# A change to a kernel

A Trainium2 kernel in raw Bass. Each change is traced through the code before it is run; then its result is given, and at the end why.

## The inputs

From the reference program:

~~~python
D_MODEL = 1024
BATCH = 1
SEQ = 512
DEPTH = 2
GRID_W = 64
CTX_LEN = 256
N_EVEN = (DEPTH + 1) // 2
N_ODD = DEPTH // 2
FOURIER_GROUPS = 4
FOURIER_DIM = 128
FOURIER_WIDTH = FOURIER_GROUPS * FOURIER_DIM
NA_HEADS = 8
NA_HEAD_DIM = 64
NA_WIDTH = NA_HEADS * NA_HEAD_DIM
NA_KH_MAX = 8
NA_KW = 16
AB_IN = FOURIER_WIDTH + 3 * NA_WIDTH
AB_OUT = FOURIER_WIDTH + NA_WIDTH
DIFF_HEADS = 8
DIFF_HEAD_DIM = 64
DIFF_V_DIM = 2 * DIFF_HEAD_DIM
DIFF_QK_WIDTH = DIFF_HEADS * 2 * DIFF_HEAD_DIM
DIFF_V_WIDTH = DIFF_HEADS * DIFF_V_DIM
ROPE_THETA = 10000.0
Q_BLOCK = 128
MLP_HIDDEN = 4 * D_MODEL
NORM_EPS = 1e-6
SUBLN_EPS = 1e-5
NEG_INF = -1e30
kernel_name = 'hybrid_fourier_natten_diffattn_dit'
_drawn_inputs = setup_inputs
def setup_inputs(seed: int = 0) -> dict:
    key = jax.random.key(seed)
    ks = jax.random.split(key, 22)
    D = D_MODEL
    def nrm(k, shape, scale):
        return jax.random.normal(k, shape, jnp.float32) * scale
    return {
        'x': nrm(ks[0], (BATCH, SEQ, D), 1.0),
        'c': nrm(ks[1], (BATCH, D), 1.0),
        'ctx': nrm(ks[2], (BATCH, CTX_LEN, D), 1.0),
        'c_ctx': nrm(ks[3], (D,), 1.0),
        'w_mod': nrm(ks[4], (DEPTH, D, 6 * D), 0.5 * D ** -0.5),
        'b_mod': nrm(ks[5], (DEPTH, 6 * D), 0.02),
        'norm_mix_g': 1.0 + nrm(ks[6], (DEPTH, D), 0.02),
        'norm_mlp_g': 1.0 + nrm(ks[7], (DEPTH, D), 0.02),
        'w_mlp_in': nrm(ks[8], (DEPTH, D, MLP_HIDDEN), D ** -0.5),
        'w_mlp_out': nrm(ks[9], (DEPTH, MLP_HIDDEN, D), MLP_HIDDEN ** -0.5),
        'w_in_ab': nrm(ks[10], (N_EVEN, D, AB_IN), D ** -0.5),
        'w_out_ab': nrm(ks[11], (N_EVEN, AB_OUT, D), AB_OUT ** -0.5),
        'na_rpb': nrm(ks[12], (N_EVEN, NA_HEADS, 2 * NA_KH_MAX - 1, 2 * NA_KW - 1), 0.1),
        'w_qkv_diff': nrm(ks[13], (N_ODD, D, 2 * DIFF_QK_WIDTH + DIFF_V_WIDTH), D ** -0.5),
        'w_out_diff': nrm(ks[14], (N_ODD, DIFF_V_WIDTH, D), DIFF_V_WIDTH ** -0.5),
        'diff_lq1': nrm(ks[15], (N_ODD, DIFF_HEAD_DIM), 0.1),
        'diff_lk1': nrm(ks[16], (N_ODD, DIFF_HEAD_DIM), 0.1),
        'diff_lq2': nrm(ks[17], (N_ODD, DIFF_HEAD_DIM), 0.1),
        'diff_lk2': nrm(ks[18], (N_ODD, DIFF_HEAD_DIM), 0.1),
        'diff_subln_g': 1.0 + nrm(ks[19], (N_ODD, DIFF_V_DIM), 0.02),
        'final_norm_g': 1.0 + nrm(ks[20], (D,), 0.02),
    }
def setup_inputs(seed=0):
    import zlib
    import numpy as np
    out = dict(_drawn_inputs(seed))
    spreads = {}
    factors = {'norm_mix_g': 8.0,
     'norm_mlp_g': 4.524,
     'na_rpb': 8.0,
     'diff_lq1': 6.785,
     'diff_lk1': 8.0,
     'diff_lq2': 7.208,
     'diff_lk2': 200.0,
     'diff_subln_g': 200.0,
     'final_norm_g': 25.963}
    for name, (base, spread) in spreads.items():
        noise = np.random.default_rng([zlib.crc32(name.encode()), seed]).standard_normal(out[name].shape)
        drawn = base * np.exp(spread * noise) if base else spread * noise
        out[name] = jnp.asarray(drawn.astype(out[name].dtype))
    for name, factor in factors.items():
        out[name] = (out[name] * factor).astype(out[name].dtype)
    return out
~~~

## The kernel

This version passes the check below. Parts that the changes do not touch are left out, as marked.

~~~python
from contextlib import ExitStack, contextmanager
import numpy as np
import concourse.bass as bass
from concourse import mybir
F32 = mybir.dt.float32
F32R = mybir.dt.float32r
ALU = mybir.AluOpType
ACT = mybir.ActivationFunctionType
AX = mybir.AxisListType
P = 128
D = 1024
KT = D // P
LAT, CTX = 512, 256
TOK = LAT + CTX
NT = TOK // P
ROWS, COLS = 8, 64
HEADS, HD = 8, 64
HID_BLOCKS = 4
EPS, SUB_EPS = 1e-6, 1e-5
# ... lines 20 to 27 left out
SLOTS = 4
# ... lines 29 to 31 left out
PE_MODS = 12
RING = 4
# ... lines 34 to 41 left out
class Steps:
    def __init__(self, eng, sem):
        self.eng, self.sem, self.n = eng, sem, 0
    def wait(self, ins):
        ins.then_inc(self.sem, 1)
        self.n = self.n + 1
        self.eng.wait_ge(self.sem, self.n)
# ... lines 49 to 55 left out
def build(nc, t):
    ctx = ExitStack()
    with ctx:
        base = 16512
        def at(name, shape, dt, offset):
            return nc.alloc_sbuf_tensor_at(name, shape, dt, offset=offset)
        size = lambda *shape: int(np.prod(shape)) * 4
        x_at = base
        a_at = x_at + size(TOK, KT)
# ... lines 65 to 68 left out
        rest = con_at + 5632
# ... lines 70 to 79 left out
        def const(name, shape, dt=F32):
            o = c_off[0]
            c_off[0] += (size(*shape[1:]) + 31) // 32 * 32
            assert c_off[0] <= rest
            return at(name, shape, dt, o)
        ident = const("ident", [P, P])
# ... lines 86 to 92 left out
        eps_c = const("eps_c", [P, 2])
        stat = const("stat", [P, 64])
# ... lines 95 to 100 left out
        subg = const("subg", [P, 2])
        ctmp = at("ctmp", [P, KT, 2], F32, mod_at)
        mod_ring = at("mod_ring", [P, RING, 512], F32, mod_at)
        mod_acc = at("mod_acc", [P, 2, 512], F32, mod_at + size(RING, 512))
# ... lines 105 to 141 left out
        j_at = a_at
        o0_hi = at("o0_hi", [P, 4, TOK], F32R, a_at + size(8, TOK))
        o0_lo = at("o0_lo", [P, 4, TOK], F32R, a_at + size(12, TOK))
# ... lines 145 to 152 left out
        q_hi = [at(f"q_hi{i}", [P, TOK], F32R, qk_at[i]) for i in range(HPAIRS)]
        k_hi = [at(f"k_hi{i}", [P, TOK], F32R, qk_at[i] + size(TOK)) for i in range(HPAIRS)]
        last_at = j_at + 3 * size(2, TOK)
        q_lo = [at(f"q_lo{i}", [P, TOK], F32R, x_at + size(i, TOK) if i < 3 else last_at) for i in range(HPAIRS)]
        k_lo = [at(f"k_lo{i}", [P, TOK], F32R, x_at + size(4 + i, TOK) if i < 3 else last_at + size(TOK))
                for i in range(HPAIRS)]
        assert last_at + size(2, TOK) <= a_at + size(8, TOK)
        group_sum = const("group_sum", [P, 2])
        mask = const("mask", [P, 3, 32])
        q1 = at("q1", [P, HEADS, LAT], F32, rest)
        k1 = at("k1", [P, HEADS, TOK], F32, rest + size(HEADS, LAT))
        v1 = at("v1", [P, NT, D], F32, rest + size(HEADS, LAT + TOK))
        cs_at = rest + size(HEADS, LAT + TOK) + size(NT, D)
        cosb = at("cosb", [P, LAT], F32, cs_at)
        sinb = at("sinb", [P, LAT], F32, cs_at + size(LAT))
        rt = at("rt", [P, 3, LAT], F32, cs_at + size(2, LAT))
        pair_at = [a_at, a_at + size(2, LAT + TOK)]
# ... lines 170 to 173 left out
        turn_at = a_at + size(4, LAT + TOK)
        aturn = [at(f"aturn{p}", [P, NT, 256], F32, turn_at + p * size(NT, 256)) for p in range(2)]
        o_raw = at("o_raw", [P, HEADS, LAT], F32, turn_at + 2 * size(NT, 256))
        assert turn_at + 2 * size(NT, 256) + size(HEADS, LAT) <= raw_at
        aprob = at("aprob", [P, 3, 2, TOK], F32, cs_at)
        l_at = cs_at + size(6, TOK)
        l_first = at("l_first", [P, 4 * HEADS], F32, l_at)
        l_eps = at("l_eps", [P, 4 * HEADS], F32, l_at + size(4 * HEADS))
        assert l_at + size(8 * HEADS) <= 229360
# ... lines 183 to 195 stand in the diff
            return ctx.enter_context(nc.semaphore(name))
        cond_in = sem("cond_in")
        consts_in = sem("consts_in")
# ... lines 199 to 201 left out
        oneh_in = sem("oneh_in")
# ... lines 203 to 209 left out
        mod_done = sem("mod_done")
        exp_c = sem("exp_c")
        cact_ok = sem("cact_ok")
        group_ok = sem("group_ok")
# ... lines 214 to 243 left out
        qk_out = sem("qk_out")
# ... lines 245 to 248 left out
        u_lo_s = sem("u_lo_s")
# ... lines 250 to 280 left out
        kl1 = sem("kl1")
        leps_ok = sem("leps_ok")
# ... lines 283 to 293 left out
        sub_mm = sem("sub_mm")
        sub_sqrt = sem("sub_sqrt")
        sub_rec = sem("sub_rec")
        sub_bc = sem("sub_bc")
        sub_t = sem("sub_t")
        sub_hi = sem("sub_hi")
# ... lines 300 to 317 left out
        def mod_banks(m):
            return (m, 2 + m) if m < 2 else (4, 5)
# ... lines 320 to 341 left out
        both = ((0, 0, LAT), (1, LAT, CTX))
# ... lines 343 to 368 left out
        def _(sp):
# ... lines 370 to 409 left out
            for u in range(FIRST["out0"]):
                load_unit(u + SLOTS, u % SLOTS)
                if u == FIRST["v0"]:
                    sp.wait_ge(unit_done, FIRST["v0"])
                    sp.wait_ge(mod_done, PE_MODS)
# ... lines 415 to 438 left out
            def mlp_loads(layer, b, mod, last=False):
                for i in range(16):
                    u = FIRST[f"mlp{layer}"] + i
                    load_unit(u + SLOTS + 16 * b, u % SLOTS)
                    if mod and i in MOD_AT[last]:
                        j, ks = MOD_AT[last][i]
# ... lines 445 to 450 left out
            sp.wait_ge(mod_done, 24)
            sp.dma_start(cosb[:], t["cos"]).then_inc(table_in, 16)
            sp.dma_start(sinb[:], t["sin"]).then_inc(table_in, 16)
            for u in range(FIRST["k1"], FIRST["out1"]):
# ... lines 455 to 462 stand in the diff
                mlp_loads(1, b, False)
            for i in range(16 - SLOTS):
                u = FIRST["mlp1"] + i
# ... lines 466 to 477 left out
        def _(pool):
# ... lines 479 to 488 left out
            def norm(i, nxt):
                if i:
                    low(nxt + AHEAD, (nxt + AHEAD) % SLOTS, 4)
                tok = part(i, 1)[3]
                for k in range(KT):
# ... lines 494 to 498 left out
                    nc.gpsimd.tensor_tensor(h_lo[:, k, tok], tmp_b[:, k % 2, tok], h_hi[:, k, tok].bitcast(F32),
                                            op=ALU.subtract).then_inc(h_made, 1)
# ... lines 501 to 521 left out
            def bias_low(hp, v):
                for i in range(2):
                    pool.wait_ge(bh_made, 6 * hp + 2 * v + i + 1)
                    nc.gpsimd.tensor_tensor(bias_lo[:, hp % 2, i, v], bias[:, hp % 2, i, v], bias_hi[i][v][:].bitcast(F32),
                                            op=ALU.subtract).then_inc(bl_made, 1)
            def heads_low(hp):
# ... lines 528 to 530 left out
                nc.gpsimd.tensor_tensor(q_lo[hp][:], q0[:, hp], q_hi[hp][:].bitcast(F32), op=ALU.subtract).then_inc(ql_made, 1)
                pool.wait_ge(kh_made, hp + 1)
                nc.gpsimd.tensor_tensor(k_lo[hp][:], k0[:, hp], k_hi[hp][:].bitcast(F32), op=ALU.subtract).then_inc(kl_made, 1)
            def out_low(j):
                hp, sl = j // 3, slice(256 * (j % 3), 256 * (j % 3) + 256)
                pool.wait_ge(oh_made, j + 1)
                nc.gpsimd.tensor_tensor(o0_lo[:, hp, sl], o0_raw[j % 2][:], o0_hi[:, hp, sl].bitcast(F32),
                                        op=ALU.subtract).then_inc(ol_made, 1)
# ... lines 539 to 573 left out
            def keys_low1(h):
# ... lines 575 to 578 left out
                ins.then_inc(kl1, 1)
# ... lines 580 to 617 left out
        def _(act):
# ... lines 619 to 637 left out
            def squares_part(i, m, j):
                x, _, cols, tok = part(i, j)
# ... lines 640 to 653 left out
            def h_high(i, j, k):
                _, v, _, tok = part(i, j)
# ... lines 656 to 687 left out
            def last_tail():
# ... lines 689 to 691 left out
                for m in range(4, KT):
                    squares_part(4, m, 1)
                    if m > 4:
                        nc.scalar.activation(x_gain[:, m - 5], xl[:, m, 256:LAT], ACT.Copy,
                                             scale=gains[:, 4, m:m + 1]).then_inc(gain_made, 1)
                norm_root(4, 1)
                act.wait_ge(norm_rows, 10)
                nc.scalar.activation(rows_last[:], ps[:, 7, 0:256], ACT.Copy).then_inc(rows_copied, 1)
# ... lines 700 to 729 left out
            nc.scalar.activation(ctmp[:], cond[:], ACT.Exp, scale=-1.0).then_inc(exp_c, 1)
            def half_rows(m):
# ... lines 732 to 735 left out
                nc.scalar.activation(mod_acc[:, m % 2], ps[:, bank], ACT.Copy).then_inc(half_out, 1)
# ... lines 737 to 765 left out
            for i in range(4):
# ... lines 767 to 770 left out
                for bank, c0, n in both if i < 3 else even:
                    ins = nc.scalar.activation(f_hi[:, i, c0:c0 + n], ps[:, 2 * f_pair(i) + bank, 0:n], ACT.Copy)
# ... lines 773 to 776 left out
            nc.scalar.activation(dft_hi[:], dft_raw[:], ACT.Copy).then_inc(dft_hi_s, 1)
            for name, dst, scale in (("q0", q0, -1.0 / 8), ("k0", k0, 1.0)):
                for i in range(4):
# ... lines 780 to 782 left out
                    for bank, c0, n in even:
                        ins = nc.scalar.activation(dst[:, i, c0:c0 + n], ps[:, 2 * (u % 2) + bank, 0:n],
                                                   ACT.Copy, scale=scale)
                    ins.then_inc(qk_out, 1)
# ... lines 787 to 792 stand in the diff
                                     ps[:, V_BANK[n % 6]], ACT.Copy).then_inc(u_hi_s, 1)
            for i in range(5):
                high_u(FIRST["dft"] + i + AHEAD)
            for g in range(4):
                act.wait_ge(unit_done, FIRST["dft"] + 4)
                nc.scalar.activation(y_hi[:, g, 0:LAT], ps[:, g], ACT.Copy).then_inc(y_hi_s, 1)
            for g in range(2):
                act.wait_ge(unit_done, FIRST["dft"] + 5)
                nc.scalar.activation(y_hi[:, 2 * g:2 * g + 2, LAT:TOK],
                                     ps[:, 6 + g].rearrange("p (g c) -> p g c", g=2), ACT.Copy).then_inc(y_hi_s, 1)
            for i in range(2):
                high_u(FIRST["v0"] + i + AHEAD)
            def queries_high(hp):
                if hp == 1:
                    act.wait_ge(unit_done, FIRST["out0"])
                nc.scalar.activation(q_hi[hp][:], q0[:, hp], ACT.Copy).then_inc(qh_made, 1)
            def keys_high(hp):
                nc.scalar.activation(k_hi[hp][:], k0[:, hp], ACT.Copy).then_inc(kh_made, 1)
            def bias_high(hp, v):
# ... lines 812 to 814 left out
                for i in range(2):
                    nc.scalar.activation(bias_hi[i][v][:], bias[:, hp % 2, i, v], ACT.Copy).then_inc(bh_made, 1)
            def exps0(g, i):
# ... lines 818 to 821 left out
                nc.scalar.activation(prob0[:, c, 0:w], ps[:, c, 0:w], ACT.Exp, scale=-1.0, bias=stat[:, c:c + 1],
                                     accum_out=stat[:, 4 + c:5 + c]).then_inc(e_made, 1)
            def spread_rows(j):
# ... lines 825 to 827 left out
                nc.scalar.activation(o0_raw[j % 2][:], ps[:, 6 + j % 2, 256:512], ACT.Copy).then_inc(rows_out, 1)
            def out_high(j):
                act.wait_ge(od_made, j + 1)
                nc.scalar.activation(o0_hi[:, j // 3, 256 * (j % 3):256 * (j % 3) + 256], o0_raw[j % 2][:],
                                     ACT.Copy).then_inc(oh_made, 1)
            act.wait_ge(mod_done, PE_MODS)
            nc.scalar.activation(ident_r[:], ident[:], ACT.Copy).then_inc(ident_ok, 1)
# ... lines 835 to 842 left out
            for n in range(NT):
                nc.scalar.activation(v0[:, n], ps[:, V0_BANK[n]], ACT.Copy).then_inc(v0_out, 1)
            for g in range(NTILES + 5):
                hp, t_ = g // NT, g % NT
# ... lines 847 to 870 left out
            for i in range(16):
# ... lines 872 to 874 left out
                if i < 8:
                    act.wait_ge(unit_done, u + 1)
                    nc.scalar.activation(k1[:, i, LAT:TOK], ps[:, 2 * (i % 3) + 1, 0:CTX], ACT.Copy).then_inc(kc_out, 1)
            def keys_high1(h):
                nc.scalar.activation(akh[h % 2][:], k1[:, h], ACT.Copy).then_inc(kh1, 1)
            for j in range(2):
                for i in range(4 - j):
                    high_u(FIRST["v1"] + 4 * j + i + AHEAD)
                if j == 0:
                    act.wait_ge(rope_done, 1)
                    act.wait_ge(unit_done, FIRST["v1"] + 4)
                    for n in range(NT):
                        nc.scalar.activation(v1[:, n, 0:512], ps[:, V1_BANK[0][n]], ACT.Copy).then_inc(v1_out, 1)
# ... lines 888 to 892 left out
            for n in range(0, NT, 2):
                act.wait_ge(v1_full, n + 1)
                nc.scalar.activation(v1[:, n, 512:D], ps[:, V1_BANK[1][n]], ACT.Copy).then_inc(v1_out, 1)
            def turned1(n, j):
                m = n // 2
                act.wait_ge(tr1, 2 * n + j + 1)
                if n % 2 == 0 and j == 0 and m >= 2:
                    act.wait_ge(pv1, m - 1)
                nc.scalar.activation(aturn[m % 2][:, 3 * j:3 * j + 3, P * (n % 2):P * (n % 2) + P],
                                     turn_ps.rearrange("p (c q) -> p c q", c=3), ACT.Copy).then_inc(th1, 1)
            def out_copy(m):
                act.wait_ge(pv1, m + 1)
                nc.scalar.activation(o_raw[:, m // 2, 256 * (m % 2):256 * (m % 2) + 256], out_ps,
                                     ACT.Copy).then_inc(o1, 1)
            def exps(n, i):
                act.wait_ge(m1, 2 * n + 2)
                if n >= 3 and i == 0:
                    act.wait_ge(tr1, 2 * n - 4)
                c = 16 + 2 * (n % 2) + i
                total = stat[:, 22 + n % 3:23 + n % 3] if i else l_first[:, n:n + 1]
# ... lines 913 to 938 stand in the diff
                if i < 4:
                    squares(3, i)
            tail(3, FIRST["mlp1"])
            mlp(1)
        @block.vector
        def _(dve):
            st = Steps(dve, dsteps)
            V = nc.vector
            tt = V.tensor_tensor
            def mod_step(k, target, vs):
                dve.wait_ge(mod_in[k % RING], target)
                w = mod_ring[:, k % RING]
                for v in range(vs):
                    if k == 0:
                        ins = V.tensor_scalar(mod_acc[:, v], w, cact[:, 0, v:v + 1], None, ALU.mult)
                    else:
                        dve.wait_ge(dsteps, st.n + 1 - vs)
# ... lines 956 to 959 left out
                dve.wait_ge(dsteps, st.n)
                dve.sem_inc(mod_used, 1)
                if k == KT - 1:
                    st.wait(V.tensor_copy(acc_hi[:, 0:vs], mod_acc[:, 0:vs]))
                    tt(acc_lo[:, 0:vs], mod_acc[:, 0:vs], acc_hi[:, 0:vs].bitcast(F32), op=ALU.subtract).then_inc(mod_summed, 1)
            def early_steps(m, ks):
                acc = early_acc[m % 2]
                for k in ks:
                    dve.wait_ge(big_in[2][k // 4], mod_slot(m)[1])
                    for v in range(2):
                        if k == 0:
                            ins = V.tensor_scalar(acc[:, v], mod_w[2][:, k], cact[:, 0, v:v + 1], None, ALU.mult)
                        else:
                            dve.wait_ge(dsteps, st.n - 1)
# ... lines 974 to 977 left out
                    if k % 4 == 3:
                        dve.wait_ge(dsteps, st.n)
                        dve.sem_inc(early_used, 1)
            def early_split(m):
                st.wait(V.tensor_copy(acc_hi[:], early_acc[m % 2][:]))
                tt(early_lo[m % 2][:], early_acc[m % 2][:], acc_hi[:].bitcast(F32), op=ALU.subtract).then_inc(mod_summed, 1)
            def extract(b, j, vs, m=None):
# ... lines 985 to 997 left out
                dve.wait_ge(dsteps, st.n)
                st.wait(V.tensor_reduce(modr[:, 0:vs], acc[:, 0:vs], AX.X, ALU.add))
# ... lines 1000 to 1002 left out
                ins.then_inc(mod_done, 1)
            def scales(i, halves=(0, 1)):
                m = 12 * (i // 2) + 2 * (1 + 3 * (i % 2))
                vs = 2 if i < 3 else 1
                for a in halves:
                    dve.wait_ge(mod_done, (2 + 2 * a, PE_MODS, 24, 24)[i])
                    st.wait(V.scalar_tensor_tensor(out=gs[:, i, 0:vs, 4 * a:4 * a + 4], in0=mods[:, m + a, 0:vs, :], scalar=1.0,
                                                   in1=gains[:, i, 4 * a:4 * a + 4].unsqueeze(1).broadcast_to([P, vs, 4]),
                                                   op0=ALU.add, op1=ALU.mult))
            def sum_squares(i, m):
# ... lines 1013 to 1016 left out
                else:
                    dve.wait_ge(sq_summed, WHOLE[i] + m)
                    tt(ssum[:, 0:n], ssum[:, 0:n], tmp_b[:, m % 2, 0:n], op=ALU.add).then_inc(sq_summed, 1)
            def sum_part(i, m, j):
                tok = part(i, j)[3]
# ... lines 1022 to 1025 left out
                tt(ssum[:, tok], ssum[:, tok], tmp_b[:, m % 2, tok], op=ALU.add).then_inc(sqp_summed[j], 1)
            def norm_root(i, j):
                c0, c1 = part(i, j)[3].start // P, part(i, j)[3].stop // P
                dve.wait_ge(norm_sqrt, 2 * i + j + 1)
                st.wait(V.reciprocal(stat[:, 48 + c0:48 + c1], stat[:, 40 + c0:40 + c1]))
# ... lines 1031 to 1033 left out
            def add_part(i, m, j):
# ... lines 1035 to 1042 left out
                V.scalar_tensor_tensor(out=x[:, m, cols], in0=ps[:, 2 * (u % 2) + j, 0:width(cols)],
                                       scalar=gate((i - 1) // 2, 2 if i % 2 else 5, v, m), in1=x[:, m, cols],
                                       op0=ALU.mult, op1=ALU.add).then_inc(x_added if j else first_added, 1)
            def t_part(i, j, k):
                x, v, cols, tok = part(i, j)
# ... lines 1048 to 1051 left out
                V.scalar_tensor_tensor(out=tmp_a[:, k % 2, tok], in0=x[:, k, cols], scalar=gs[:, i, v, k:k + 1],
                                       in1=ps[:, 6 + j, 0:width(cols)], op0=ALU.mult, op1=ALU.mult).then_inc(t_made, 1)
            def h_low(i, k):
                _, v, _, tok = part(i, 0)
# ... lines 1056 to 1058 left out
                V.scalar_tensor_tensor(out=h_lo[:, k, tok], in0=tmp_a[:, k % 2, tok], scalar=gate(i // 2, 3 * (i % 2), v, k),
                                       in1=h_hi[:, k, tok].bitcast(F32), op0=ALU.add, op1=ALU.subtract).then_inc(h_made, 1)
# ... lines 1061 to 1112 left out
            def result(j, k):
                cols = part(4, j)[2]
                V.scalar_tensor_tensor(out=out_t[:, k, cols], in0=xl[:, k, cols], scalar=gains[:, 4, k:k + 1],
                                       in1=ps[:, 6 + j, 0:width(cols)], op0=ALU.mult, op1=ALU.mult).then_inc(out_made, 1)
# ... lines 1117 to 1145 left out
            def hidden(layer, b, i):
# ... lines 1147 to 1154 left out
                st.wait(V.tensor_copy(hid_hi[:, i, 0:n], tmp_b[:, i % 2, 0:n]))
                tt(hid_lo[:, i, 0:n], tmp_b[:, i % 2, 0:n], hid_hi[:, i, 0:n].bitcast(F32),
                   op=ALU.subtract).then_inc(hid_made, 1)
# ... lines 1158 to 1184 left out
            st.wait(V.memset(cact_wide[:], 0.0))
            st.wait(V.memset(mod_acc[:, 0, 0:P], 1.0))
            st.wait(V.tensor_copy(ones_r[:], mod_acc[:, 0, 0:P]))
            V.memset(eps_c[:, 0:1], EPS)
            st.wait(V.memset(eps_c[:, 1:2], SUB_EPS))
            dve.sem_inc(ones_ok, 1)
            dve.wait_ge(exp_c, 1)
            st.wait(V.tensor_scalar(ctmp[:], ctmp[:], 1.0, None, ALU.add))
            st.wait(V.reciprocal(ctmp[:], ctmp[:]))
            st.wait(tt(cact[:], cond[:], ctmp[:], op=ALU.mult))
            V.tensor_copy(cact_wide[:, :, 0:2], cact[:]).then_inc(cact_ok, 1)
            def half_add(m):
                dve.wait_ge(half_turned, half_index(m) + 1)
                c = chunk_of(m)
                tt(mods[:, c], ps[:, mod_banks(m)[1], 0:8].rearrange("p (c v) -> p v c", v=2),
                   b_mod[:, c].unsqueeze(1).broadcast_to([P, 2, 4]), op=ALU.add).then_inc(mod_done, 1)
            dve.wait_ge(x_in, 32)
            tt(ssum[:, 0:LAT], xl[:, 0], xl[:, 0], op=ALU.mult).then_inc(sq_made, 1)
            tt(ssum[:, LAT:TOK], xc[:, 0], xc[:, 0], op=ALU.mult).then_inc(sq_summed, 1)
            sum_squares(0, 1)
            sum_squares(0, 2)
            dve.wait_ge(consts_in, 16 * 6)
            lam = lam_in[:].rearrange("p (a b) -> p a b", b=2)
            tt(lam_t[0:HD, 0:2], lam[:, :, 0], lam[:, :, 1], op=ALU.mult).then_inc(lam_ok, 1)
            V.tensor_reduce(group_sum[:], ident[:].rearrange("p (g v) -> p v g", g=4)[:, 0:2], AX.X, ALU.add).then_inc(group_ok, 1)
            V.tensor_scalar(subg[:, 1:2], subg[:, 0:1], 1.0 - LAM_INIT, None, ALU.mult)
            for m in range(3, 6):
                sum_squares(0, m)
            for m in (6, 7):
                for j in range(2):
                    sum_part(0, m, j)
            half_add(0)
            dve.wait_ge(lam_exp, 1)
            st.wait(V.scalar_tensor_tensor(out=lam_t[:, 4:5], in0=lam_t[:, 3:4], scalar=LAM_INIT,
                                           in1=lam_t[:, 2:3], op0=ALU.subtract, op1=ALU.subtract))
# ... lines 1220 to 1228 left out
            def f_low(i):
                u = FIRST["f"] + i
                dve.wait_ge(f_hi_s, i + 1)
                for bank, c0, n in both if i < 3 else even:
                    ins = tt(f_lo[:, i, c0:c0 + n], ps[:, 2 * f_pair(i) + bank, 0:n],
                             f_hi[:, i, c0:c0 + n].bitcast(F32), op=ALU.subtract)
                ins.then_inc(f_out, 1)
            early_steps(4, range(4))
# ... lines 1237 to 1244 stand in the diff
            dve.wait_ge(dft_lo_s, 1)
            early_steps(5, (2, 3))
            for m in (5, 6, 7):
# ... lines 1248 to 1250 left out
                early_split(m)
# ... lines 1252 to 1255 left out
            for n in range(2 * NT):
                sl = slice(2 * (n % 2), 2 * (n % 2) + 2)
                dve.wait_ge(u_hi_s, n + 1)
                tt(u_lo[:, n // 2, sl].rearrange("p g c -> p (g c)"), ps[:, V_BANK[n % 6]],
                   u_hi[:, n // 2, sl].rearrange("p g c -> p (g c)").bitcast(F32), op=ALU.subtract).then_inc(u_lo_s, 1)
            scales(1)
            for g in range(4):
                dve.wait_ge(y_hi_s, g + 1)
                tt(y_lo[:, g, 0:LAT], ps[:, g], y_hi[:, g, 0:LAT].bitcast(F32), op=ALU.subtract).then_inc(y_lo_s, 1)
            for g in range(2):
                dve.wait_ge(y_hi_s, 5 + g)
                sl = slice(2 * g, 2 * g + 2)
                tt(y_lo[:, sl, LAT:TOK], ps[:, 6 + g].rearrange("p (g c) -> p g c", g=2),
                   y_hi[:, sl, LAT:TOK].bitcast(F32), op=ALU.subtract).then_inc(y_lo_s, 1)
            def least(g, i):
                dve.wait_ge(s_made, 2 * g + i + 1)
                c = 2 * (g % 2) + i
                V.tensor_reduce(stat[:, c:c + 1], ps[:, c, 0:span(g)], AX.X, ALU.min).then_inc(m_made, 1)
            def inverse(g):
# ... lines 1275 to 1278 left out
                V.reciprocal(stat[:, r:r + 2], stat[:, c:c + 2]).then_inc(r_made, 1)
# ... lines 1280 to 1284 left out
            def out_scaled(j):
                dve.wait_ge(rows_out, j + 1)
                tt(o0_raw[j % 2][:], ps[:, 6 + j % 2, 0:256], o0_raw[j % 2][:], op=ALU.mult).then_inc(od_made, 1)
# ... lines 1288 to 1311 left out
            for i in range(16):
# ... lines 1313 to 1317 left out
                st.wait(V.stream_shuffle(rt[:, 0], src, swap))
                V.scalar_tensor_tensor(out=rt[:, 1], in0=src, scalar=f, in1=cosb[:], op0=ALU.mult,
                                       op1=ALU.mult).then_inc(rope_read, 1)
                st.wait(V.scalar_tensor_tensor(out=rt[:, 2], in0=rt[:, 0], scalar=f, in1=sinb[:], op0=ALU.mult, op1=ALU.mult))
                dve.wait_ge(rope_read, i + 1)
                st.wait(tt(dst, rt[:, 1], rt[:, 2], op=ALU.add))
            dve.sem_inc(rope_done, 1)
            for n in range(1, NT, 2):
                if n < NT - 1:
                    dve.wait_ge(v1_full, n + 1)
                else:
                    dve.wait_ge(unit_done, FIRST["out1"])
                V.tensor_copy(v1[:, n, 512:D], ps[:, V1_BANK[1][n]]).then_inc(v1_dve, 1)
            def least1(n):
                for i in range(2):
                    dve.wait_ge(s1, 2 * n + 2)
                    c = 16 + 2 * (n % 2) + i
                    V.tensor_reduce(stat[:, c:c + 1], scores_ps(n)[:, TOK * i:TOK * i + TOK], AX.X, ALU.min).then_inc(m1, 1)
            def ratio(n):
                dve.wait_ge(e1, 2 * n + 2)
                c, d = 22 + n % 3, 28 + 2 * (n % 3)
                st.wait(V.reciprocal(stat[:, d:d + 1], stat[:, c:c + 1]))
                st.wait(V.tensor_scalar(stat[:, d + 1:d + 2], stat[:, d:d + 1], lam_t[:, 4:5], l_first[:, n:n + 1],
                                        ALU.mult, ALU.mult))
            def combine(n):
# ... lines 1343 to 1351 stand in the diff
            for n in range(N1):
                ratio(n)
                combine(n)
# ... lines 1355 to 1369 stand in the diff
                        dve.wait_ge(sub_lo, h - 1)
                    tt(sub_x[:, h % 2], o_raw[:, h], ps[:, 4 + h % 2], op=ALU.mult).then_inc(sub_t, 1)
                if h >= 1:
                    dve.wait_ge(sub_hi, h)
                    V.scalar_tensor_tensor(out=o1_lo[:, h - 1], in0=sub_x[:, (h - 1) % 2], scalar=subg[:, 1:2],
                                           in1=o1_hi[:, h - 1].bitcast(F32), op0=ALU.mult,
                                           op1=ALU.subtract).then_inc(sub_lo, 1)
# ... lines 1377 to 1386 left out
        def _(pe):
            mm = nc.tensor.matmul
# ... lines 1389 to 1419 left out
            def mod_mm(b, j):
                pe.wait_ge(mod_done, PE_MODS + 3 * b + j)
# ... lines 1422 to 1426 left out
            def norm_sums(i, j):
                tok = part(i, j)[3]
# ... lines 1429 to 1433 left out
            def norm_spread(i, j):
                tok = part(i, j)[3]
# ... lines 1436 to 1438 left out
            def tail(i, u, hi, lo, after_first=None):
                def half(m, j):
                    s, tok = (u + m) % SLOTS, part(i, j)[3]
# ... lines 1442 to 1465 left out
            def first_three(i, u, pairs):
# ... lines 1467 to 1470 left out
                for p in range(2):
                    tok = part(i, p)[3]
# ... lines 1473 to 1491 left out
            def head_three(p, steps):
                tok = part(0, p)[3]
# ... lines 1494 to 1570 left out
            def early_mm(m):
                pe.wait_ge(mod_summed, m - 3)
                if m > 4:
                    pe.wait_ge(mod_done, MOD_ORDER.index(m - 1) + 1)
                for v in range(2):
                    mm(ps[:, 6 + v], ones_r[:], early_lo[m % 2][:, v], start=True, stop=False)
                    ins = mm(ps[:, 6 + v], ones_r[:], acc_hi[:, v], start=False, stop=True)
                ins.then_inc(mod_rows, 1)
            def half_turn(m):
                pe.wait_ge(half_out, half_index(m) + 1)
                if m == 0:
                    pe.wait_ge(group_ok, 1)
                if m == 3:
                    pe.wait_ge(mod_done, m)
                elif m > 8:
                    pe.wait_ge(mod_done, MOD_ORDER.index(m - 1) + 1)
                for c in range(4):
                    ins = mm(ps[:, mod_banks(m)[1], 2 * c:2 * c + 2], mod_acc[:, m % 2, P * c:P * c + P], group_sum[:],
                             start=True, stop=True)
                ins.then_inc(half_turned, 1)
            pe.wait_ge(ones_ok, 1)
            def hold(n, bank):
                for _ in range(n):
                    mm(ps[:, bank].rearrange("p (c q) -> p c q", c=4), ones_r[:],
                       ones_r[:].unsqueeze(1).broadcast_to([P, 4, P]), start=True, stop=True)
# ... lines 1596 to 1598 left out
            mm(ps[:, 6, 0:2], ones[0:HD, :], lam_t[0:HD, 0:2], start=True, stop=True).then_inc(lam_mm, 1)
# ... lines 1600 to 1620 left out
            pe.wait_ge(mod_done, 4)
# ... lines 1622 to 1624 left out
            for i in range(12):
# ... lines 1626 to 1628 left out
                elif i >= 6:
                    pe.wait_ge(qk_out, i - 5)
# ... lines 1631 to 1641 left out
                if i == 3:
                    pe.wait_ge(f_out, 3)
                    half_mm(8)
                elif i in (5, 7, 9):
# ... lines 1646 to 1655 stand in the diff
                    g = 2 * (n % 2) + j
# ... lines 1657 to 1669 stand in the diff
                                    (w_hi[:, s, 512 * j:512 * j + 512], w_lo[:, s, 512 * j:512 * j + 512]),
                                    i == 0 and j == 0, i == 3 and j == 1)
                ins.then_inc(unit_done, 1)
# ... lines 1673 to 1678 stand in the diff
                    n = 4 + j % 2
                    ins = three(ps[:, 6 + g // 2, 256 * (g % 2):256 * (g % 2) + 256], (u_hi[:, n, g, c], u_lo[:, n, g, c]),
                                (w_hi[:, s, 256 * j:256 * j + 256], w_lo[:, s, 256 * j:256 * j + 256]), j == 0, j == 3)
            ins.then_inc(unit_done, 1)
# ... lines 1683 to 1687 left out
            def scores(g):
                hp, t_ = g // NT, g % NT
                if t_ == 0:
# ... lines 1691 to 1696 left out
                tok = slice(P * t_, P * t_ + P)
# ... lines 1698 to 1721 left out
            def weigh(g):
                hp, t_, b = g // NT, g % NT, 6 + g // 2 % 2
                pe.wait_ge(th_made, 2 * g + 2)
                pe.wait_ge(r_made, g + 1)
                if g == 0:
                    pe.wait_ge(v0_out, NT)
# ... lines 1728 to 1748 left out
            pe.wait_ge(mod_done, PE_MODS)
# ... lines 1750 to 1788 left out
            def scores1(n):
                h, p = n // 4, n // 4 % 2
                if n % 4 == 0:
                    pe.wait_ge(ql1, h + 1)
                    pe.wait_ge(kl1, h + 1)
                if n >= 2:
                    pe.wait_ge(e1, 2 * n - 2)
                elif n == 0:
                    pe.wait_ge(v1_out, NT + 1)
                else:
                    pe.wait_ge(v1_out, NT + 2)
                    pe.wait_ge(v1_dve, 2)
                tok = slice(P * (n % 4), P * (n % 4) + P)
# ... lines 1802 to 1820 left out
            def turn1(n, j):
                if j == 0:
                    pe.wait_ge(a1, n + 1)
                if n or j:
                    pe.wait_ge(th1, 2 * n + j)
                else:
                    pe.wait_ge(v1_out, NT + 3)
                for c in range(3):
                    ins = nc.tensor.transpose(turn_ps[:, P * c:P * c + P],
                                              aprob[:, n % 3, 0, P * (3 * j + c):P * (3 * j + c) + P], ident[:])
                ins.then_inc(tr1, 1)
            def weigh1(m, j):
                h = m // 2
                pe.wait_ge(th1, 4 * m + 3 + j)
                if m >= 1 and j == 0:
                    pe.wait_ge(o1, m)
                for c in range(3 * j, 3 * j + 3):
                    ins = mm(out_ps, v1[:, c, P * h:P * h + P], aturn[m % 2][:, c], start=c == 0, stop=c == NT - 1)
# ... lines 1839 to 1859 stand in the diff
            scores1(1)
            pe.wait_ge(v1_dve, 3)
# ... lines 1862 to 1901 stand in the diff
            for i in range(2, 4):
                u = FIRST["out1"] + i
                pe.wait_ge(x_added, 40 + i - 1)
# ... lines 1905 to 1908 left out
def _order():
    t = np.arange(LAT)
# ... lines 1911 to 1925 left out
def _tables():
# ... lines 1927 to 1933 left out
    freq = np.float32(10000.0) ** (-np.arange(nf, dtype=np.float32) / np.float32(nf))
    ang = np.zeros((P, LAT), np.float32)
    sign = np.zeros((P, 1), np.float32)
    for p in range(P):
        pos = order // COLS if p % 64 < 32 else order % COLS
        ang[p] = pos.astype(np.float32) * freq[p % nf]
        sign[p] = -1.0 if p % 32 < nf else 1.0
    cos = np.cos(ang.astype(np.float64)).astype(np.float32)
    sin = (np.sin(ang.astype(np.float64)) * sign).astype(np.float32)
    mask = np.zeros((P, 3, 32), np.float32)
    for v, qt in ((0, 0), (1, 1), (2, 3)):
        col = 16 * qt + np.arange(P) // ROWS
        start = np.clip(col - 8, 0, COLS - 16)
# ... lines 1947 to 1959 stand in the diff
    out = []
    for v, qt in ((0, 0), (1, 1), (2, 3)):
        qc, qr = 16 * qt + q // ROWS, q % ROWS
        kc, kr = WINDOW[qt] // ROWS + k // ROWS, k % ROWS
        dr = kr[None] - qr[:, None] + 7
        dc = np.clip(kc[None] - qc[:, None], -15, 15) + 15
        out.append(rpb[:, dr, dc])
    return np.stack(out, axis=2)
def _columns(v):
    v = v.reshape(v.shape[:-1] + (v.shape[-1] // P, P))
    return np.moveaxis(v, -1, 0)
# ... lines 1971 to 2004 left out
~~~

## The check

Each version is built for the chip and then run in the instruction-level simulator with its race detector on. The run must end, and the outputs must be finite and agree with the reference within bounds. A version can fail by a data race, a semaphore race, a deadlock, NaN or inf, wrong values, a read of memory that it has not written, or a refusal by the build. The simulator fills memory that was never written with NaN and refuses most reads of bytes that still belong to an earlier tile.

## Change 1, to the kernel above

~~~diff
--- before.py
+++ after.py
@@ -183,13 +183,15 @@
         o1_hi = at("o1_hi", [P, HEADS, LAT], F32R, rest)
         o1_lo = at("o1_lo", [P, HEADS, LAT], F32R, rest + size(HEADS, LAT))
         k1_at = rest + size(HEADS, LAT)
-        sq_at = [rest + size(i + 1, LAT) for i in range(HEADS - 1)] + [k1_at + size(TOK)]
+        sq_at = [rest + size(i + 1, LAT) for i in range(HEADS - 1)] + [k1_at + size(6, TOK)]
         osq = [at(f"osq{i}", [P, LAT], F32, sq_at[i]) for i in range(HEADS)]
-        oneh = at("oneh", [P, HEADS, HEADS], F32, k1_at + size(TOK) + size(LAT))
-        selh = at("selh", [HEADS, HEADS, P], F32, k1_at + size(6, TOK))
-        sub_r = at("sub_r", [P, 2, LAT], F32, x_at + size(KT, LAT))
+        oneh = at("oneh", [P, HEADS - 1, 32], F32, k1_at + size(TOK) + size(LAT))
+        sub_r = at("sub_r", [P, 2, 2, P], F32, x_at + size(KT, LAT))
+        sub_rh = at("sub_rh", [P, 2, P], F32R, x_at + size(KT, LAT) + size(4, P))
+        sub_rl = at("sub_rl", [P, 2, P], F32R, x_at + size(KT, LAT) + size(6, P))
+        l_wide = at("l_wide", [P, 4, 32], F32, k1_at + size(6, TOK) + size(LAT))
+        pick = at("pick", [P, P], F32R, k1_at + size(6, TOK) + size(LAT) + size(4, 32))
         sub_x = at("sub_x", [P, 2, LAT], F32, x_at + size(KT, LAT) + size(2, LAT))
-        sub_last = at("sub_last", [1, 2, LAT], F32, a_at)
         ps = ctx.enter_context(nc.psum_tensor("ps", [P, 8, 512], F32))
         ones = ones_r[:].bitcast(F32)
         def sem(name):
@@ -455,8 +457,6 @@
                 load_unit(u + SLOTS, u % SLOTS)
             sp.wait_ge(kl1, 2)
             sp.dma_start(oneh[:], t["oneh"]).then_inc(oneh_in, 16)
-            sp.wait_ge(kl1, HEADS)
-            sp.dma_start(selh[:], t["selh"]).then_inc(oneh_in, 16)
             for u in range(FIRST["out1"], FIRST["mlp1"]):
                 load_unit(u + SLOTS, u % SLOTS)
             with sp.Fori(0, HID_BLOCKS - 1) as b:
@@ -787,6 +787,7 @@
                     if u in (5, 7, 9):
                         half_rows((u + 13) // 2)
             act.wait_ge(dft_lo_s, 1)
+            act.wait_ge(mod_done, PE_MODS)
             for n in range(2 * NT):
                 act.wait_ge(u_mm, n + 1)
                 nc.scalar.activation(u_hi[:, n // 2, 2 * (n % 2):2 * (n % 2) + 2].rearrange("p g c -> p (g c)"),
@@ -913,26 +914,37 @@
                 nc.scalar.activation(aprob[:, n % 3, i], scores_ps(n)[:, TOK * i:TOK * i + TOK], ACT.Exp, scale=-1.0,
                                      bias=stat[:, c:c + 1], accum_out=total).then_inc(e1, 1)
             N1 = 4 * HEADS
-            for n in range(N1 + 4):
+            def head_root(g):
+                act.wait_ge(sub_mm, g + 1)
+                nc.scalar.activation(sub_r[:, 0, g], ps[:, g, 0:P], ACT.Sqrt, scale=1.0 / P).then_inc(sub_sqrt, 1)
+            def head_high(h):
+                act.wait_ge(sub_t, h + 1)
+                nc.scalar.activation(o1_hi[:, h], sub_x[:, h % 2], ACT.Copy, scale=subg[:, 1:2]).then_inc(sub_hi, 1)
+            for n in range(N1):
                 for i in range(2):
-                    if 2 <= n <= N1 + 1:
+                    if n >= 2:
                         turned1(n - 2, i)
-                    if n < N1:
-                        exps(n, i)
+                    exps(n, i)
                 if n >= 5 and n % 2 == 1:
                     out_copy((n - 5) // 2)
-                if n == N1 + 1:
-                    act.wait_ge(sub_mm, 1)
-                    nc.scalar.activation(sub_r[0:HEADS - 1, 0], ps[0:HEADS - 1, 0], ACT.Sqrt,
-                                         scale=1.0 / P).then_inc(sub_sqrt, 1)
+            turned1(N1 - 2, 0)
+            nc.scalar.activation(stat[:, 63:64], eps_c[:, 0:1], ACT.Sqrt)
+            turned1(N1 - 2, 1)
+            head_root(0)
+            out_copy(N1 // 2 - 2)
+            turned1(N1 - 1, 0)
+            turned1(N1 - 1, 1)
+            head_high(0)
+            head_high(1)
+            out_copy(N1 // 2 - 1)
             act.wait_ge(sub_sq, HEADS - 1)
             act.wait_ge(o1, HEADS * PAIRS)
             nc.scalar.activation(osq[HEADS - 1][:], o_raw[:, HEADS - 1], ACT.Square).then_inc(sub_sq, 1)
-            act.wait_ge(sub_mm, 2)
-            nc.scalar.activation(sub_last[:, 0], ps[0:1, 1], ACT.Sqrt, scale=1.0 / P).then_inc(sub_sqrt, 1)
-            for h in range(HEADS):
-                act.wait_ge(sub_t, h + 1)
-                nc.scalar.activation(o1_hi[:, h], sub_x[:, h % 2], ACT.Copy, scale=subg[:, 1:2]).then_inc(sub_hi, 1)
+            head_high(2)
+            head_high(3)
+            head_root(1)
+            for h in range(4, HEADS):
+                head_high(h)
             for i in range(5):
                 u = FIRST["out1"] + i
                 high_u(u + AHEAD)
@@ -1237,8 +1249,8 @@
             for i in range(3):
                 f_low(i)
             early_steps(4, range(4, KT))
+            early_split(4)
             f_low(3)
-            early_split(4)
             early_steps(5, range(2))
             dve.wait_ge(dft_hi_s, 1)
             tt(dft_lo[:], dft_raw[:], dft_hi[:].bitcast(F32), op=ALU.subtract).then_inc(dft_lo_s, 1)
@@ -1343,9 +1355,10 @@
                 d = 29 + 2 * (n % 3)
                 V.scalar_tensor_tensor(out=aprob[:, n % 3, 0], in0=aprob[:, n % 3, 1], scalar=stat[:, d:d + 1],
                                        in1=aprob[:, n % 3, 0], op0=ALU.mult, op1=ALU.add).then_inc(a1, 1)
-            def eps_terms(n0, n1):
-                V.scalar_tensor_tensor(out=l_eps[:, n0:n1], in0=l_first[:, n0:n1], scalar=SUB_EPS * P,
-                                       in1=l_first[:, n0:n1], op0=ALU.mult, op1=ALU.mult).then_inc(leps_ok, 1)
+            def eps_terms(out, n0, n1):
+                l_heads = l_first[:, n0:n1].rearrange("p (h t) -> p h t", t=4)
+                V.scalar_tensor_tensor(out=out, in0=l_heads, scalar=SUB_EPS * P, in1=l_heads, op0=ALU.mult,
+                                       op1=ALU.mult).then_inc(leps_ok, 1)
             N1 = 4 * HEADS
             least1(0)
             least1(1)
@@ -1355,15 +1368,20 @@
                 if n + 2 < N1:
                     least1(n + 2)
                 if n == N1 - 3:
-                    eps_terms(0, N1 - 4)
+                    st.wait(V.tensor_copy(pick[:], ident[:]))
+                    st.wait(V.memset(l_wide[:, :, HEADS - 1:], 1.0))
+                    eps_terms(l_wide[:, :, 0:HEADS - 1].rearrange("p t h -> p h t"), 0, N1 - 4)
                 if n == N1 - 1:
-                    eps_terms(N1 - 4, N1)
-            dve.wait_ge(sub_sqrt, 1)
-            V.reciprocal(sub_r[0:HEADS - 1, 1], sub_r[0:HEADS - 1, 0]).then_inc(sub_rec, 1)
+                    eps_terms(l_eps[:, N1 - 4:N1].unsqueeze(1), N1 - 4, N1)
+            def head_scales(g):
+                dve.wait_ge(sub_sqrt, g + 1)
+                st.wait(V.reciprocal(sub_r[:, 1, g], sub_r[:, 0, g]))
+                st.wait(V.tensor_copy(sub_rh[:, g], sub_r[:, 1, g]))
+                tt(sub_rl[:, g], sub_r[:, 1, g], sub_rh[:, g].bitcast(F32), op=ALU.subtract).then_inc(sub_rec, 1)
+            head_scales(0)
             for h in range(HEADS + 1):
-                if h == 3:
-                    dve.wait_ge(sub_sqrt, 2)
-                    V.reciprocal(sub_last[:, 1], sub_last[:, 0]).then_inc(sub_rec, 1)
+                if h == 5:
+                    head_scales(1)
                 if h < HEADS:
                     dve.wait_ge(sub_bc, h + 1)
                     if h >= 2:
@@ -1646,10 +1664,12 @@
                     half_mm((i + 13) // 2)
             pe.wait_ge(f_out, 4)
             pe.wait_ge(dft_lo_s, 1)
-            pe.wait_ge(qk_out, 8)
-            pe.wait_ge(mod_done, PE_MODS)
             for n in range(2 * NT):
                 tok = slice(P * (n // 2), P * (n // 2) + P)
+                if n in (0, 2):
+                    pe.wait_ge(qk_out, 8 if n else 7)
+                if n == 4:
+                    pe.wait_ge(mod_done, PE_MODS)
                 if n >= 6:
                     pe.wait_ge(u_lo_s, n - 5)
                 for j in range(2):
@@ -1657,13 +1677,14 @@
                     ins = three(ps[:, V_BANK[n % 6], 256 * j:256 * j + 256], (f_hi[:, g, tok], f_lo[:, g, tok]),
                                 (dft_hi[:], dft_lo[:]), True, True)
                 ins.then_inc(u_mm, 1)
-            pe.wait_ge(u_lo_s, 2 * NT)
             for i in range(4):
                 u = FIRST["dft"] + i
                 s = u % SLOTS
                 pe.wait_ge(lo_made, u + 1)
                 for g in range(4):
                     c = slice(P * (i // 2), P * (i // 2) + P)
+                    if i == 0:
+                        pe.wait_ge(u_lo_s, 7 + g)
                     for j in range(2):
                         n = 2 * (i % 2) + j
                         ins = three(ps[:, g], (u_hi[:, n, g, c], u_lo[:, n, g, c]),
@@ -1673,6 +1694,7 @@
             u = FIRST["dft"] + 4
             s = u % SLOTS
             pe.wait_ge(lo_made, u + 1)
+            pe.wait_ge(u_lo_s, 2 * NT)
             for g in range(4):
                 for j in range(4):
                     c = slice(P * (j // 2), P * (j // 2) + P)
@@ -1839,21 +1861,16 @@
                 if j:
                     ins.then_inc(pv1, 1)
             def sub_sums(h):
-                last = h == HEADS - 1
+                g = h // (HEADS - 1)
                 pe.wait_ge(sub_sq, h + 1)
-                if last:
-                    mm(ps[0:1, 1], ones[:, 0:1], osq[h][:], start=True, stop=False)
-                else:
-                    mm(ps[0:HEADS - 1, 0], oneh[:, h, 0:HEADS - 1], osq[h][:], start=h == 0, stop=False)
+                for q in range(4):
+                    w = ones[:, 0:32] if g else oneh[:, h]
+                    mm(ps[32 * q:32 * q + 32, g, 0:P], w, osq[h][:, P * q:P * q + P], start=h in (0, HEADS - 1), stop=False)
                 if h >= HEADS - 2:
-                    pe.wait_ge(leps_ok, 2 if last else 1)
-                    le = l_eps[:].rearrange("p (h t) -> p t h", t=4)
-                    for t_ in range(4):
-                        tok = slice(P * t_, P * t_ + P)
-                        if last:
-                            ins = mm(ps[0:1, 1, tok], le[:, t_, h:], ident[:], start=False, stop=t_ == 3)
-                        else:
-                            ins = mm(ps[0:HEADS - 1, 0, tok], le[:, t_, 0:HEADS - 1], ident[:], start=False, stop=t_ == 3)
+                    pe.wait_ge(leps_ok, g + 1)
+                    for q in range(4):
+                        w = l_eps[:, N1 - 4 + q:N1 - 3 + q].broadcast_to([P, 32]) if g else l_wide[:, q]
+                        ins = mm(ps[32 * q:32 * q + 32, g, 0:P], w, ident[:], start=False, stop=True)
                     ins.then_inc(sub_mm, 1)
             N1 = 4 * HEADS
             scores1(0)
@@ -1862,40 +1879,45 @@
             for _ in range(HOLD):
                 mm(ps[:, 7].rearrange("p (c q) -> p c q", c=4), ones_r[:],
                    ones_r[:].unsqueeze(1).broadcast_to([P, 4, P]), start=True, stop=True)
-            for n in range(N1 + 1):
+            for n in range(N1):
                 if n + 2 < N1:
                     scores1(n + 2)
+                if n == N1 - 1:
+                    pe.wait_ge(oneh_in, 16)
+                    for h in range(4):
+                        sub_sums(h)
                 if n >= 1:
                     turn1(n - 1, 1)
+                if n == N1 - 1:
+                    for h in range(4, HEADS - 1):
+                        sub_sums(h)
                 if n >= 3:
                     weigh1((n - 3) // 2, (n - 3) % 2)
-                if n == N1 - 1:
-                    pe.wait_ge(oneh_in, 32)
-                    for h in range(4):
-                        sub_sums(h)
-                if n == N1:
-                    for h in range(4, HEADS - 1):
-                        sub_sums(h)
-                if n < N1:
+                if n < N1 - 1:
                     turn1(n, 0)
-            weigh1(N1 // 2 - 1, 0)
-            weigh1(N1 // 2 - 1, 1)
-            sub_sums(HEADS - 1)
-            pe.wait_ge(sub_rec, 1)
+            weigh1(N1 // 2 - 2, 1)
+            turn1(N1 - 1, 0)
             def spread_head(h):
                 if h >= 2:
                     pe.wait_ge(sub_t, h - 1)
-                if h < HEADS - 1:
-                    mm(ps[:, 4 + h % 2], selh[0:HEADS - 1, h], sub_r[0:HEADS - 1, 1], start=True, stop=True).then_inc(sub_bc, 1)
-                else:
-                    pe.wait_ge(sub_rec, 2)
-                    mm(ps[:, 4 + h % 2], ones[0:1, :], sub_last[:, 1], start=True, stop=True).then_inc(sub_bc, 1)
+                g, c = divmod(h, HEADS - 1)
+                pe.wait_ge(sub_rec, g + 1)
+                for q in range(4):
+                    w = pick[:, 32 * q + c:32 * q + c + 1].broadcast_to([P, P])
+                    mm(ps[:, 4 + h % 2, P * q:P * q + P], w, sub_rl[:, g], start=True, stop=False)
+                    ins = mm(ps[:, 4 + h % 2, P * q:P * q + P], w, sub_rh[:, g], start=False, stop=True)
+                ins.then_inc(sub_bc, 1)
             def head_wait(k):
                 if k + 2 < HEADS:
                     spread_head(k + 2)
+                if k == 1:
+                    sub_sums(HEADS - 1)
                 pe.wait_ge(sub_lo, k + 1)
             spread_head(0)
+            turn1(N1 - 1, 1)
             spread_head(1)
+            weigh1(N1 // 2 - 1, 0)
+            weigh1(N1 // 2 - 1, 1)
             o_t = (lambda k: o1_hi[:, k], lambda k: o1_lo[:, k])
             u = FIRST["out1"]
             unit_pair(u, u % SLOTS, u % 2, *o_t, both[:1], lambda: None, head_wait)
@@ -1947,13 +1969,12 @@
         key = WINDOW[qt] // ROWS + np.arange(32)
         ok = (key[None] >= start[:, None]) & (key[None] < start[:, None] + 16)
         mask[:, v] = np.where(ok, 0.0, -NEG)
-    oneh = np.zeros((P, HEADS, HEADS), np.float32)
-    selh = np.zeros((HEADS, HEADS, P), np.float32)
-    for h in range(HEADS):
+    oneh = np.zeros((P, HEADS - 1, 32), np.float32)
+    oneh[:, 0, HEADS - 1:] = 1.0
+    for h in range(HEADS - 1):
         oneh[:, h, h] = 1.0
-        selh[h, h] = 1.0
     return units, dict(dft128=dft128, cos=cos, sin=sin, mask=mask, ident=np.eye(P, dtype=np.float32),
-                       oneh=oneh, selh=selh)
+                       oneh=oneh)
 def _bias(rpb):
     q = np.arange(P)
     k = np.arange(256)
~~~

### Trace

1. Hunks in order.
   - Allocations: `osq7` moves, `oneh` becomes [128,7,32], and `selh` and `sub_last` go. `sub_r` is reshaped, and `sub_rh`, `sub_rl`, `l_wide`, `pick` are new.
   - SP: the `selh` DMA and its `kl1` wait go.
   - ACT: a `mod_done` wait comes before the `u_hi` copies. The tail is reordered with `head_root`, `head_high` and a Sqrt into `stat[:,63]`.
   - DVE: `early_split(4)` moves ahead of `f_low(3)`; `eps_terms` and `head_scales` change.
   - PE: the waits before the u matmuls and y matmuls are split.
   - PE: `sub_sums` writes four quadrants of banks 0 and 1, the tail order changes, and `spread_head` uses float32r.
   - Tables: `oneh` is rebuilt and `selh` is dropped.

2. Bytes relative to `k1_at`. `oneh` is 5120..6016 (7\*32\*4 = 896), `osq7` 18432..20480, `l_wide` 20480..20992, `pick` 20992..21504. The last three fill exactly k1 head 6 (6\*3072..7\*3072). `o1_lo` is 0..16384 and misses them. It overlaps `oneh` in head 2, but only `sub_sums(0..6)` read `oneh`. Those end in `sub_mm` 1, then `sub_sqrt`, then DVE, before any `o1_lo` write. The `oneh` DMA lies inside k1 head 1 (3072..6144), and `kl1 >= 2` covers that head.

3. Is k1 head 6 dead when DVE writes `pick` at n=29? DVE has passed `s1` for tile 28 or later. `scores1(28)` waits `kl1 >= 8`, so head 6's low part is made and scores are issued after it. The low part is made from the high part, so both reads are over. ACT's `osq7` write comes later still.

4. x region, relative to `x_at`: `sub_r` 16384..18432, `sub_rh` ..19456, `sub_rl` ..20480, `sub_x` 20480..24576. They touch without overlap, and the region ends at size(768,8) = 24576.

5. Are unwritten rows read? Per quadrant, `oneh` gives 32 output rows. Rows 7..31 receive head 0's squares, because `oneh[:,0,7:] = 1`. `l_wide[:,:,7:]` is memset to 1.0, and `eps_terms` fills [P,4,0:7] from `l_first` 0..27, both as [P,7,4]. Every row is positive, so the reciprocals are finite and the zeros in `pick` do not meet NaN. For g=1, `ones[:,0:32]` and `l_eps[:,28+q]` broadcast give 32 equal rows. `l_eps` 28..31 is written through `.unsqueeze(1)` as [P,1,4], matching its input.

6. Accumulation flags. h=0 uses start=True once in each quadrant of bank 0, and heads 1..6 and the eps term use start=False. The Trainium skill's PSUM page states that the clear covers bank × written quadrants, so starting quadrant 1 leaves quadrant 0's bits alone. In `spread_head` the start for q clears all of bank 4's bits. The hi matmul that follows adds only onto columns just set by the lo matmul, and finished q columns are not written again. The sum is sound.

7. Operands. In `spread_head`, `pick`, `sub_rh` and `sub_rl` are all F32R, written by `tensor_copy` or a subtract into F32R. In `sub_sums` all operands are F32. Outputs start at partitions 0/32/64/96. The stationary step of 0 is legal as an access pattern on these pages. With divmod, h=6 gives (0,6) and h=7 gives (1,0), and row 32q+c is the row written for token tile q.

8. PE/ACT tail by count.
   - PE n=31: `sub_sums(0..3)`, `turn1(30,1)` needs th1 61, `sub_sums(4..6)`, `weigh1(14,0)` needs th1 59 and o1 14.
   - ACT n=31 ends with `out_copy(13)` (pv1 14, made at PE n=30). `turned1(30,0)` then gives th1 61 (tr1 61 from PE n=30).
   - `turned1(30,1)` needs tr1 62. `head_root(0)` needs sub_mm 1 from `sub_sums(6)`, which needs leps 1 and sub_sq 7, hence o1 14: available.
   - `out_copy(14)` needs pv1 15 from `weigh1(14,1)`, which PE issues before `turn1(31,0)`. That one needs a1 32 and th1 62: available.
   - `spread_head(0)` needs sub_rec 1. DVE reaches it after combine(31), with no later PE dependence. `turn1(31,1)` needs th1 63.
   - `weigh1(15,0/1)` need th1 63/64 and o1 15.

9. Head loop. ACT `head_high(0)` and (1) need sub_t 1 and 2, hence sub_bc 2; `spread_head(1)` precedes weigh1(15). `out_copy(15)` gives o1 16, then Square gives sub_sq 8. PE `head_wait(1)` issues spread 3, then `sub_sums(7)` (sub_sq 8, leps 2), then waits sub_lo 2. `head_high(2)` and (3) need sub_t 4, hence sub_bc 4: already issued. `head_root(1)` needs sub_mm 2. DVE at h=4 needs sub_bc 5 from `head_wait(2)` and sub_hi 4. At h=5 `head_scales(1)` needs sub_sqrt 2. `spread_head(7)` in `head_wait(5)` needs sub_rec 2. No cycle appears.

10. Banks. Can `sub_sums` on bank 0 at n=31 meet exps(30)? `turn1(30,0)` already waited a1 31, and combine(30) follows e1 62. Bank 4 comes after a1 32. `sub_sums(7)` now runs inside `unit_pair`: does that pair accumulate in bank 1? `add_part` reads `2*(u%2)+j`, and `both[:1]` has j=0, so banks 0 and 2. Bank 0's Sqrt read is ordered by sub_rec 1.

11. u section. Old waits were qk_out 8 and mod_done 12 before n=0. The last q/k units drain banks 0,1 (qk_out 7) and 2,3 (qk_out 8). The new waits suit `V_BANK` starting 0,1,2,3, as do `u_lo_s` 7+g for y banks 0..3. `V_BANK` is left out. y data: i=0 reads u tiles 0,1 (steps 1..4), i=1 tiles 2,3 (steps 5..8), all below 10. i=4 waits for 12. ACT's new `mod_done` wait restores what u_mm used to carry for the `u_hi` writes. Its `half_rows` work precedes that wait, so it cannot block it.

12. `early_split(4)` before `f_low(3)`: `mod_summed` 1 no longer implies f_out 4, so `early_mm(4)` may write banks 6,7 earlier. That would meet `f_low(3)` only if `f_pair(3)` were 3. The definition and PE's placement are left out, so this remains an unseen point. `early_split(4)` itself needs nothing from `f_low(3)`, and it is the first `mod_summed` increment, so `acc_hi` has no earlier matmul reader from this sequence.

13. `stat[:,63]` lies outside printed stat uses (0..33, 40..45, 48..53), and `eps_c` was written at the start. `oneh_in` reaches 16 with one DMA, matching the PE wait of 16.

14. No printed line yields a fault. The riskiest new access is `sub_sums(7)` writing bank 1 inside the out-projection pair, closed by `both[:1]` keeping that pair to j=0. The remaining doubt is the hidden bank maps of steps 11 and 12. The forecast is a pass.

Verdict before the run: it passes the check (chance of passing: 77 in 100).

### Result

The version passed the check.

## Why change 1 passed

A near version failed with a data race:

~~~text
PsumBankConflict: PSUM bank conflict (core 0): PE WRITE(ps) and the earlier PE WRITE(ps) both use PSUM bank 4, partitions 0-31, and nothing orders them: the earlier instruction is PE instruction #6867 and engine PE is only synchronized with PE instructions through #6856. PSUM collision: two Tensor Engine matmuls from different row tiles (stationary operands at SBUF partitions 0 and 32, tiling mode 32x128) write the same PSUM bank quadrant (partitions 0-127 and 0-127) without ordering. The PE array runs different row tiles of one tiling mode concurrently; on trn2 this is NRT error 1004 (PSUM_COLLISION) at 4 or more fp32 columns per matmul and silently wrong sums at 1-2 columns.
[cut]
~~~

From that version to this one (the hunks that bear on the fault; 3 others are left out):

~~~diff
--- before.py
+++ after.py
@@ -158,6 +158,5 @@
                 for i in range(HPAIRS)]
         assert last_at + size(2, TOK) <= a_at + size(8, TOK)
-        group_sum = const("group_sum", [P, 8])
-        sel = const("sel", [P, 8], F32R)
+        group_sum = const("group_sum", [P, 2])
         mask = const("mask", [P, 3, 32])
         q1 = at("q1", [P, HEADS, LAT], F32, rest)
@@ -191,4 +190,6 @@
         sub_rh = at("sub_rh", [P, 2, P], F32R, x_at + size(KT, LAT) + size(4, P))
         sub_rl = at("sub_rl", [P, 2, P], F32R, x_at + size(KT, LAT) + size(6, P))
+        l_wide = at("l_wide", [P, 4, 32], F32, k1_at + size(6, TOK) + size(LAT))
+        pick = at("pick", [P, P], F32R, k1_at + size(6, TOK) + size(LAT) + size(4, 32))
         sub_x = at("sub_x", [P, 2, LAT], F32, x_at + size(KT, LAT) + size(2, LAT))
         ps = ctx.enter_context(nc.psum_tensor("ps", [P, 8, 512], F32))
@@ -1334,5 +1335,4 @@
                 st.wait(tt(dst, rt[:, 1], rt[:, 2], op=ALU.add))
             dve.sem_inc(rope_done, 1)
-            V.tensor_copy(sel[:], group_sum[:])
             for n in range(1, NT, 2):
                 if n < NT - 1:
@@ -1368,7 +1369,9 @@
                     least1(n + 2)
                 if n == N1 - 3:
-                    eps_terms(0, N1 - 4)
+                    st.wait(V.tensor_copy(pick[:], ident[:]))
+                    st.wait(V.memset(l_wide[:, :, HEADS - 1:], 1.0))
+                    eps_terms(l_wide[:, :, 0:HEADS - 1].rearrange("p t h -> p h t"), 0, N1 - 4)
                 if n == N1 - 1:
-                    eps_terms(N1 - 4, N1)
+                    eps_terms(l_eps[:, N1 - 4:N1].unsqueeze(1), N1 - 4, N1)
             def head_scales(g):
                 dve.wait_ge(sub_sqrt, g + 1)
@@ -1866,12 +1869,7 @@
                 if h >= HEADS - 2:
                     pe.wait_ge(leps_ok, g + 1)
-                    le = l_eps[:].rearrange("p (h t) -> p t h", t=4)
                     for q in range(4):
-                        if g:
-                            ins = mm(ps[32 * q:32 * q + 32, 1, 0:P], le[:, q, h:].broadcast_to([P, 32]), ident[:],
-                                     start=False, stop=True)
-                        else:
-                            ins = mm(ps[32 * q:32 * q + HEADS - 1, 0, 0:P], le[:, q, 0:HEADS - 1], ident[:],
-                                     start=False, stop=True)
+                        w = l_eps[:, N1 - 4 + q:N1 - 3 + q].broadcast_to([P, 32]) if g else l_wide[:, q]
+                        ins = mm(ps[32 * q:32 * q + 32, g, 0:P], w, ident[:], start=False, stop=True)
                     ins.then_inc(sub_mm, 1)
             N1 = 4 * HEADS
@@ -1906,8 +1904,7 @@
                 pe.wait_ge(sub_rec, g + 1)
                 for q in range(4):
-                    rows = slice(32 * q, 32 * q + HEADS - 1)
-                    w = sel[rows, c:c + 1].broadcast_to([HEADS - 1, P])
-                    mm(ps[:, 4 + h % 2, P * q:P * q + P], w, sub_rl[rows, g], start=True, stop=False)
-                    ins = mm(ps[:, 4 + h % 2, P * q:P * q + P], w, sub_rh[rows, g], start=False, stop=True)
+                    w = pick[:, 32 * q + c:32 * q + c + 1].broadcast_to([P, P])
+                    mm(ps[:, 4 + h % 2, P * q:P * q + P], w, sub_rl[:, g], start=True, stop=False)
+                    ins = mm(ps[:, 4 + h % 2, P * q:P * q + P], w, sub_rh[:, g], start=False, stop=True)
                 ins.then_inc(sub_bc, 1)
             def head_wait(k):
~~~

The place most easily broken is `spread_head`. Each head's scales must be taken from four row groups, starting at partitions 32q, into one bank, `ps[:, 4 + h % 2]`.

The near version sliced both operands with `rows = slice(32 * q, 32 * q + HEADS - 1)`. Its stationary operands therefore started at partitions 0, 32, 64 and 96, and all wrote bank 4 or 5 across 128 partitions. The message names bank 4, stationary starts 0 and 32 and mode 32x128. That is likely the q=0 and q=1 matmuls of an even head.

The deciding rule is in the message and on the Trainium skill's PSUM page: different row tiles of one tiling mode may not write one bank × quadrant unordered. Issue order on PE does not help.

This version contracts over all 128 partitions. `pick[:, 32 * q + c:32 * q + c + 1].broadcast_to([P, P])` is one identity column, and the moving operands are the whole `sub_rl[:, g]` and `sub_rh[:, g]`. Every matmul has the same full row tile.

The price is that all 128 rows are multiplied, so all must be finite. `oneh[:, 0, HEADS - 1:] = 1.0`, the 32-row outputs and the memset of `l_wide` provide that.

`sub_sums` still splits its output at 32q. Those are column tiles on different partitions of the bank, which the same page allows.

The trace in hindsight. The forecast was right. The outcome was reached without the main risk. Step 7 recorded that "Outputs start at partitions 0/32/64/96" but asked nothing about row tiles, and step 14 called `sub_sums(7)` the riskiest access. Step 5 does close the cost of the wide contraction: the filler rows are positive, so the zeros of `pick` meet finite numbers. Steps 2, 3, 8 and 9 recount correctly. Steps 10, 11 and 12 rest partly on left-out lines: `scores_ps`, `unit_pair`, `V_BANK` and `f_pair`. The pass settles their bank and ordering doubts for the simulator only; no chip run is given.

To carry over. When a change selects 32-row groups by partition-sliced matmul operands that write one PSUM bank, check the operands' start partitions for different row tiles. When a full 128-partition contraction with a one-hot column does it, check that every unselected row is written and finite.
